# A change to a kernel

A Trainium2 kernel in raw Bass. Each change is traced through the code before it is run; then its result is given, and at the end why.

## The inputs

From the reference program:

~~~python
D_MODEL = 1024
BATCH = 1
SEQ = 256
DEPTH = 2
GRID_W = 64
CTX_LEN = 256
HEAD_DIM = 64
GROUP_HEADS = 4
GROUP_WIDTH = GROUP_HEADS * HEAD_DIM
N_MIXERS = 4
MIX_WIDTH = N_MIXERS * GROUP_WIDTH
SWA_KV_HEADS = 2
SWA_WINDOW = 128
SWA_BLOCK = 128
MLA_Q_RANK = 256
MLA_KV_RANK = 128
MLA_NOPE = 64
MLA_ROPE = 32
MLA_V = 64
DIFF_QK = 32
DIFF_V = 64
NA_KH = 8
NA_KW = 16
N_GROUPS = 4
EXPERTS_PER_GROUP = 8
N_EXPERTS = N_GROUPS * EXPERTS_PER_GROUP
EXPERT_HIDDEN = 256
TOP_K_IN_GROUP = 2
Q_BLOCK = 128
ROPE_BASE = 10000.0
NORM_EPS = 1e-5
NEG_INF = -1e30
DN_ALPHA = (2 * DEPTH) ** 0.25
DN_BETA = (8 * DEPTH) ** -0.25
SWA_SCALE = HEAD_DIM ** -0.5
MLA_SCALE = (MLA_NOPE + MLA_ROPE) ** -0.5
DIFF_SCALE = DIFF_QK ** -0.5
NA_SCALE = HEAD_DIM ** -0.5
D_IN = sum(IN_SPLITS)
IN_CUTS = tuple(int(v) for v in np.cumsum(IN_SPLITS)[:-1])
kernel_name = 'hymba_style_hybrid_dit_block'
~~~

The reference program's inputs, by name, type and shape:

~~~text
x: float32 [1, 256, 1024]
c: float32 [1, 1024]
ctx: float32 [1, 256, 1024]
c_ctx: float32 [1024]
w_mod: float32 [2, 1024, 6144]
b_mod: float32 [2, 6144]
w_in: float32 [2, 1024, 2464]
attn_sink: float32 [2, 4]
mla_q_norm: float32 [2, 256]
w_uq: float32 [2, 256, 384]
mla_kv_norm: float32 [2, 128]
w_ukv: float32 [2, 128, 512]
lam_q1: float32 [2, 32]
lam_k1: float32 [2, 32]
lam_q2: float32 [2, 32]
lam_k2: float32 [2, 32]
diff_subln: float32 [2, 64]
na_rpb: float32 [2, 4, 15, 31]
w_out: float32 [2, 1024, 1024]
ln1_g: float32 [2, 1024]
ln1_b: float32 [2, 1024]
w_group: float32 [2, 1024, 4]
b_group: float32 [2, 4]
w_router: float32 [2, 1024, 32]
b_router: float32 [2, 32]
w_gate: float32 [2, 4, 8, 1024, 256]
w_up: float32 [2, 4, 8, 1024, 256]
w_down: float32 [2, 4, 8, 256, 1024]
ln2_g: float32 [2, 1024]
ln2_b: float32 [2, 1024]
~~~

## The kernel

This version passes the check below. Parts that the changes do not touch are left out, as marked.

~~~python
import math
from contextlib import ExitStack
import concourse.bass as bass
from concourse import mybir
P = 128
D = 1024
KD = D // P
SEQ = 256
CTX = 256
TOK = SEQ + CTX
DEPTH = 2
D_IN = 2464
GRID_W = 64
NE = 32
FH = 256
ALPHA = (2 * DEPTH) ** 0.25
EPS = 1e-5
NEG = -1e30
F32 = mybir.dt.float32
BF16 = mybir.dt.bfloat16
ALU = mybir.AluOpType
ACT = mybir.ActivationFunctionType
AX = mybir.AxisListType.X
CH = 64
C_ID, C_P16, C_P8, C_BLK = 0, 128, 256, 384
C_COS64, C_SIN64, C_COS32, C_SIN32 = 512, 768, 1024, 1280
C_SWA, C_NA = 1536, 2048
C_IOTA = 2560
C_UP = C_IOTA + 16
C_UPX = C_UP + P
C_UP64 = C_UPX + 65
C_THR = C_UP64 + 32
C_SLOT = C_THR + 8
C_ALL = C_SLOT + CH
V_MOD, V_LN1G, V_LN1B, V_LN2G, V_LN2B, V_QN, V_KVN, V_SUB, V_C, V_CC = 0, 48, 56, 64, 72, 80, 82, 83, 84, 92
R_SINK, R_LAM, R_RB = 0, 4, 132
R_ALL = 168
SH1, SC1, G1, SH2, SC2, G2 = 0, 8, 16, 24, 32, 40
MOD_COLS = 768
MOD_J = MOD_COLS // P
IN_PARTS = [(0, 512), (512, 416), (928, 768), (1696, 768)]
SLOT = 6144
SLOTS = 3
EXTRA = SLOTS
CHUNKS = [NE + 2 * TOK // CH, NE + 2 * SEQ // CH]
T_FIRST, T_ALL, T_N = 0, NE, NE + 1
def load_plan():
    plan = [("mod", 0, c) for c in range(3)] + [("in", 0, c) for c in range(4)]
    plan += [("mod", 0, c) for c in range(3, 8)] + [("mod", 1, c) for c in range(8)]
    experts = [e for e in range(NE) if e != EXTRA]
    plan += [("out", 0, c) for c in range(2)] + [("exp", 0, e) for e in experts]
    plan += [("in", 1, c) for c in range(4)] + [("out", 1, c) for c in range(2)] + [("exp", 1, e) for e in experts]
    return plan
PLAN = load_plan()
INDEX = {w: i for i, w in enumerate(PLAN)}
DMAS = {"mod": 1, "in": 1, "out": 1, "exp": 2}
def arrival(i):
    return i % SLOTS, 16 * sum(DMAS[PLAN[j][0]] for j in range(i % SLOTS, i + 1, SLOTS))
def gate_arrival(i):
    return 16 * sum(PLAN[j][0] == "exp" for j in range(i % SLOTS, i + 1, SLOTS))
def attention_units(l):
    def of(mixer):
        return [[(mixer, h, qt, 0 if qt < 2 else 2) for h in (2 * pair, 2 * pair + 1)]
                for pair in range(2) for qt in range(4 if l == 0 else 2)]
    pairs = [p for both in zip(of("a"), of("c")) for p in both] + of("b") + of("d")
    return [u for p in pairs for u in p]
GROUPS = [
# ... lines 68 to 75 left out
ROPED = ("qa", "ka", "kr", "qd", "kd", "mq")
BY_ACT = ROPED + ("ssq", "sskv", "qn")
LAST_OF_PART = {("va", 0): 0, ("kr", 0): 1, ("vd", 1): 2, ("vn", 1): 3}
PART_OF = {"qa": 0, "ka": 0, "va": 0, "pq": 1, "pkv": 1, "kr": 1, "qd": 2, "kd": 2, "vd": 2, "qn": 3, "kn": 3, "vn": 3}
NACT = [sum(n in BY_ACT for n, _ in GROUPS[:g + 1]) for g in range(len(GROUPS))]
NDVE = [sum(n not in BY_ACT for n, _ in GROUPS[:g + 1]) for g in range(len(GROUPS))]
ROPES = [g for g, (n, _) in enumerate(GROUPS) if n in ROPED]
GI = {g: i for i, g in enumerate(GROUPS)}
SCALE = {"qa": 64 ** -0.5, "ka": 1.0, "kr": 1.0, "qd": 32 ** -0.5, "kd": 1.0, "mq": 96 ** -0.5, "qn": 64 ** -0.5}
PROJ_BANKS = 4
RING = 16
def build(nc, x, ctx_in, w_mod, w_in, w_uq, w_ukv, w_out, w_route, w_gate, w_up, w_down, vecs, rows, bias_na, consts, out):
    with ExitStack() as st:
        def sb(name, shape):
            return st.enter_context(nc.sbuf_tensor(name, shape, F32))
        def sem(name):
            return st.enter_context(nc.semaphore(name))
        def per_layer(name):
            return [sem(f"{name}_{l}") for l in range(DEPTH)]
        TQ = [TOK, SEQ]
# ... lines 96 to 103 left out
        def part(o, *dims):
            n = math.prod(dims)
            v = region[:, o:o + n]
            if len(dims) == 1:
                return v
            return v.rearrange("p (a b) -> p a b", a=dims[0])
        QM = part(0, 4, TOK)
        KM = part(2048, 4, TOK)
        QA = part(4096, 2, TOK)
        KA = part(5120, TOK)
        QDf = part(5632, 2, TOK)
        KDf = part(6656, 2, TOK)
        QN = part(7680, 2, TOK)
        KN = part(8704, 2, TOK)
        V = part(9728, 4, 896)
        VOFF = {"a": 0, "c": 128, "d": 384, "b": 640}
        cst = sb("cst", [P, C_ALL])
# ... lines 121 to 124 left out
        tab = st.enter_context(nc.sbuf_tensor("tab", [P, DEPTH, 65], mybir.dt.int32))
        pos = st.enter_context(nc.sbuf_tensor("pos", [P, DEPTH, 8], mybir.dt.int32))
        gate = sb("gate", [P, DEPTH, 8])
# ... lines 128 to 134 left out
        ones = sb("ones", [P, P])
# ... lines 136 to 148 left out
        rt = part(1536, 4, 104)
        lg = part(1952, 4, 36)
        oh = [part(2096 + 128 * i, 4, NE) for i in range(3)]
        posp = part(2480, 4, NE)
        nch = part(2608, 8)
        nrep = part(2616, P)
# ... lines 155 to 164 left out
        def hpart(i, q):
            return hparts[:, i, q // 2, (q % 2) * 512:(q % 2 + 1) * 512]
        def first_left(l, q):
            return 4 * TQ[0] // P * l + max(1, 2 * q)
        def split_done(l, q):
            return 4 * TQ[0] // P * l + min(2 * q + 3, 4 * TQ[l] // P)
# ... lines 171 to 181 left out
        bank = [st.enter_context(nc.psum_tensor(f"bank{i}", [P, 512], F32)) for i in range(8)]
# ... lines 183 to 232 left out
        s_rexpd = sem("s_rexpd")
# ... lines 234 to 261 left out
        s_dch = sem("s_dch")
# ... lines 263 to 265 left out
        slot_outs = nc.dram_tensor("slot_outs", (CHUNKS[0] * CH, D), F32, kind="Internal").ap()
# ... lines 267 to 275 left out
        def dest(name, i):
            return {"qa": lambda: QA[:, i, :], "ka": lambda: KA[:, :], "qd": lambda: QDf[:, i, :], "kd": lambda: KDf[:, i, :],
                    "qn": lambda: QN[:, i, :], "kn": lambda: KN[:, i, :], "mq": lambda: QM[:, i, :],
                    "kr": lambda: KM[:, 0, :]}[name]()
        def width(l, name):
            return TQ[l] if name in ("qa", "qd", "qn", "mq", "ssq") or name == "pq" else TOK
        def released(i):
            kind, l, c = PLAN[i]
            if kind == "mod":
                return s_mod, 8 * l + c + 1
            if kind == "in":
                return s_grp[l], GI[[g for g, p in LAST_OF_PART.items() if p == c][0]] + 1
            if kind == "out":
                return s_y[l], 4 * (c + 1)
            raise ValueError(kind)
        def mod_bank(i):
            return bank[6 + i % 2] if i < 3 else bank[7]
        @block.sync
        def _(sp):
# ... lines 295 to 318 left out
            while i < len(PLAN):
# ... lines 320 to 329 left out
                    def next_expert(e, back, slot, gate_here):
                        done = sp.value_load(tab[0:1, l, bass.ds(e - (back - 1), 1)], min_val=1, max_val=CHUNKS[l])
                        sp.wait_ge(s_dn[l], done)
                        load("exp", l, e, slot, gate_here)
# ... lines 334 to 347 left out
                if i >= SLOTS:
                    okind, ol, oc = PLAN[i - SLOTS]
                    if okind == "exp":
                        done = sp.value_load(tab[0:1, ol, oc + 1:oc + 2], min_val=1, max_val=CHUNKS[ol])
                        sp.wait_ge(s_dn[ol], done)
                        if oc == NE - 1:
                            for t in range(TQ[ol] // P):
                                sp.wait_ge(s_gat[t], 32 * (ol + 1))
# ... lines 356 to 364 left out
        def _(pool):
            nc.gpsimd.memset(cT[:, :, :], 0.0)
            nc.gpsimd.memset(onesD[:, :], 1.0 / D)
            nc.gpsimd.memset(epst[:, :], EPS)
            nc.gpsimd.memset(ones[:, :], 1.0).then_inc(s_ones, 1)
            pool.wait_ge(s_small, 16 * 4)
            for l in range(DEPTH):
# ... lines 372 to 374 left out
                for h in range(4):
                    nc.gpsimd.tensor_tensor(biasm[:, h, :, :], biasm[:, h, :, :],
                                            cst[:, C_NA:C_NA + 512].rearrange("p (a k) -> p a k", a=2), ALU.add).then_inc(s_biasm[l], 1)
                if TQ[l] > SEQ:
                    for m in range(KD):
                        pool.wait_ge(ln["x"], KD * 2 * l + m + 1)
                        nc.gpsimd.tensor_scalar(hT[:, m, SEQ:TOK], xT[:, m, SEQ:TOK], modT1[:, l, SC2 + m, 1:2],
                                                modT[:, l, SH2 + m, 1:2], ALU.mult, ALU.add).then_inc(s_h2p[l], 1)
                nt = TQ[l] // P
                for q in range(2 * nt + 1):
# ... lines 385 to 393 left out
                pool.sem_inc(s_yfree[l], 1)
                total = pool.value_load(tab[0:1, l, T_ALL:T_ALL + 1], min_val=NE, max_val=CHUNKS[l])
                with pool.Fori(0, total) as g:
                    pool.wait_ge(s_yev[l], g + 1)
# ... lines 398 to 401 left out
                for t in range(nt):
                    for a, y in ((0, y1), (1, y2)):
                        pool.indirect_dma_start(out=y[:, t, :], out_offset=None, in_=slot_outs[:, :],
                                                in_offset=bass.IndirectOffsetOnAxis(ap=pos[:, l, 4 * a + t:4 * a + t + 1], axis=0)).then_inc(s_gat[t], 16)
        @block.scalar
        def _(act):
            chain = [0]
            def link(ins):
                chain[0] += 1
                ins.then_inc(s_ach, 1)
                act.wait_ge(s_ach, chain[0])
            act.dma_start(cst[:, :], consts[:, :]).then_inc(s_small, 16)
            act.dma_start(vrow[:, :, :], vecs.rearrange("l p n -> p l n")).then_inc(s_small, 16)
            act.dma_start(rowv[:, :, :], rows.rearrange("l p n -> p l n")).then_inc(s_small, 16)
            act.dma_start(wr[:, :, :, :].rearrange("p l k n -> p (l k) n"),
                          w_route.rearrange("l (k p) n -> p (l k) n", p=P)).then_inc(s_small, 16)
            def small_weights(l):
                act.dma_start(wuq[:, :, :], w_uq[l].rearrange("(k p) n -> p k n", p=P)).then_inc(s_wqkv[l], 16)
                act.dma_start(wukv[:, :], w_ukv[l]).then_inc(s_wqkv[l], 16)
            def small_bias(l):
                act.dma_start(biasm[:, :, :, :].rearrange("p h a k -> p (h a) k"),
                              bias_na[l].rearrange("h (a p) k -> p (h a) k", p=P)).then_inc(s_bias[l], 16)
# ... lines 424 to 445 left out
            def gated(l, m, src, chunk):
                ins = act.activation(zT[:, m, 0:SEQ], src[:, 0:SEQ], ACT.Copy, scale=modT[:, l, chunk + m, 0:1])
                if TQ[l] > SEQ:
                    ins = act.activation(zT[:, m, SEQ:TOK], src[:, SEQ:TOK], ACT.Copy, scale=modT[:, l, chunk + m, 1:2])
                return ins
            for l in range(DEPTH):
# ... lines 452 to 481 left out
                if l == 0:
                    act.dma_start(slot_outs.rearrange("(p a) (c n) -> p (a c) n", p=P, n=P),
                                  onesD[:, :].unsqueeze(1).to_broadcast([P, CHUNKS[0] * CH // P * KD, P])).then_inc(s_fill, 16)
                act.wait_ge(s_grp[l], len(GROUPS))
                for v in range(len(units[l]) + 2):
# ... lines 487 to 526 left out
                def router_exp(j):
                    act.wait_ge(s_rexp, 2 * l + j + 1)
                    c0, c1 = (0, 4) if j == 0 else (100, 101)
                    act.activation(rt[:, 0:nn, c0:c1], rt[:, 0:nn, c0:c1], ACT.Exp).then_inc(s_rexpd, 1)
                for q in range(2 * nn + 1):
                    if q in (2 * nn - 4, 2 * nn - 2):
# ... lines 533 to 542 left out
                act.wait_ge(s_tab, l + 1)
                total = act.value_load(tab[0:1, l, T_ALL:T_ALL + 1], min_val=NE, max_val=CHUNKS[l])
                with act.Fori(0, total) as g:
                    act.wait_ge(s_hg[l], g + 1)
# ... lines 547 to 558 left out
        def _(dve):
            chain = [0]
            def link(ins):
                chain[0] += 1
                ins.then_inc(s_dch, 1)
                dve.wait_ge(s_dch, chain[0])
# ... lines 565 to 569 left out
            for l in range(DEPTH):
                lam = rowv[:, l, R_LAM:R_LAM + 128].rearrange("p (a b n) -> p a b n", a=2, b=2)
                link(vec.tensor_tensor(lamt[:, :, :], lam[:, :, 0, :], lam[:, :, 1, :], ALU.mult))
                vec.tensor_reduce(lams[:, 2 * l:2 * l + 2], lamt[:, :, :], AX, ALU.add).then_inc(s_lamp, 1)
                dve.wait_ge(s_lamp, l + 1)
                vec.tensor_scalar(nsink[:, l, :], rowv[:, l, R_SINK:R_SINK + 4], -1.0, None, ALU.mult)
            dve.wait_ge(s_lame, 1)
            dve.wait_ge(s_colv, 2)
            for l in range(DEPTH):
                lam_init = 0.8 - 0.6 * math.exp(-0.3 * l)
                link(vec.tensor_tensor(nlam[:, l:l + 1], lams[:, 2 * l + 1:2 * l + 2], lams[:, 2 * l:2 * l + 1], ALU.subtract))
                link(vec.tensor_scalar(nlam[:, l:l + 1], nlam[:, l:l + 1], -lam_init, None, ALU.add))
                link(vec.tensor_scalar(subg[:, l:l + 1], colv[:, l, V_SUB:V_SUB + 1], 1.0 - lam_init, None, ALU.mult))
            for k in range(KD):
                dve.wait_ge(s_tp, k + 1)
                vec.tensor_copy(xT[:, k, :], bank[2 + k % 2][:, :]).then_inc(s_xT, 1)
            def mod_rows(l, c):
                dve.wait_ge(s_mod, 8 * l + c + 1)
                vec.tensor_copy(mrow[:, :], mod_bank(8 * l + c)[0:96, 0:256]).then_inc(s_mrow, 1)
            def mod_columns(l, c):
                dve.wait_ge(s_mtr, 8 * l + c + 1)
                src = mod_bank(8 * l + c)[:, 256:448].rearrange("p (h j n) -> p j h n", h=2, j=3)
                cols = slice(c * MOD_J, (c + 1) * MOD_J)
                bias = colv[:, l, cols].rearrange("p (j h) -> p j h", h=2)
                for a in range(2):
                    vec.tensor_tensor(modT[:, l, cols, a].rearrange("p (j h) -> p j h", h=2), src[:, :, :, a], bias, ALU.add)
                    ins = vec.scalar_tensor_tensor(modT1[:, l, cols, a].rearrange("p (j h) -> p j h", h=2), src[:, :, :, a], 1.0, bias,
                                                   ALU.add, ALU.add)
                ins.then_inc(s_modT, 1)
            for c in range(3):
                mod_rows(0, c)
                mod_columns(0, c)
            def layer_norm_dve(l, w):
                i0 = 2 * l + w
                n = TQ[l]
                for m in range(KD):
                    if w == 0:
                        dve.wait_ge(s_yg[l], m + 1)
                    else:
                        dve.wait_ge(s_yh[l], KD * (n // SEQ - 1) + m + 1)
                    vec.scalar_tensor_tensor(zT[:, m, 0:n], xT[:, m, 0:n], ALPHA, zT[:, m, 0:n], ALU.mult, ALU.add).then_inc(ln["z"], 1)
                dve.wait_ge(ln["mean"], i0 + 1)
                for m in range(KD):
                    dve.wait_ge(ln["z"], KD * i0 + m + 1)
                    vec.tensor_tensor(zT[:, m, 0:n], zT[:, m, 0:n], bank[4][:, 0:n], ALU.subtract).then_inc(ln["cent"], 1)
                dve.wait_ge(ln["std"], i0 + 1)
                link(vec.reciprocal(rstd[:, 0:n], rstd[:, 0:n]))
                for m in range(KD):
                    vec.tensor_tensor(zT[:, m, 0:n], zT[:, m, 0:n], rstd[:, 0:n], ALU.mult).then_inc(ln["zn"], 1)
            for l in range(DEPTH):
                n = TQ[l]
# ... lines 621 to 626 left out
                for m in range(KD):
                    vec.tensor_scalar(hT[:, m, 0:SEQ], xT[:, m, 0:SEQ], modT1[:, l, SC1 + m, 0:1],
                                      modT[:, l, SH1 + m, 0:1], ALU.mult, ALU.add).then_inc(s_h1d[l], 1)
                def rope(r):
                    g = ROPES[r]
# ... lines 632 to 635 left out
                    dve.wait_ge(s_perm[l], r + 1)
                    vec.tensor_tensor(ropet[lo:hi, r % 2, :], bank[4 + r % 2][lo:hi, 0:SEQ], cst[lo:hi, sin:sin + SEQ], ALU.mult)
                    link(vec.tensor_tensor(d, d, cst[lo:hi, cos:cos + SEQ], ALU.mult))
                    vec.tensor_tensor(d, d, ropet[lo:hi, r % 2, :], ALU.add).then_inc(s_rope[l], 1)
                    if name == "kr":
                        dve.wait_ge(s_rope[l], r + 1)
# ... lines 642 to 644 left out
                for g, (name, i) in enumerate(GROUPS):
                    if (name, i) == ("mq", 0):
                        for j in range(2):
                            w = TOK if j else n
                            dve.wait_ge(s_eva[l], NACT[GI[("sskv" if j else "ssq", 0)]])
                            link(vec.reciprocal(prstd[:, j, 0:w], prstd[:, j, 0:w]))
                        for j in range(3):
                            w = TOK if j == 2 else n
                            col = V_KVN if j == 2 else V_QN + j
                            vec.scalar_tensor_tensor(praw[:, j, 0:w], praw[:, j, 0:w], colv[:, l, col:col + 1],
                                                     prstd[:, 1 if j == 2 else 0, 0:w], ALU.mult, ALU.mult).then_inc(s_pn[l], 1)
                    if name not in BY_ACT:
                        dve.wait_ge(s_grp[l], g + 1)
# ... lines 658 to 677 left out
                def normalise_c(j):
                    dve.wait_ge(s_cstd, 3 * l + 3)
                    link(vec.reciprocal(sqr[:, j, 0:n], sqr[:, j, 0:n]))
                    vec.scalar_tensor_tensor(attnT[:, 4 + j, 0:n], attnT[:, 4 + j, 0:n], subg[:, l:l + 1], sqr[:, j, 0:n],
                                             ALU.mult, ALU.mult).then_inc(s_cn, 1)
                uf = first[l]
                vof = [v for v in range(len(units[l])) for _ in range(uf[v + 1] - uf[v])]
                mods = [(0, c) for c in range(3, 8)] + [(1, c) for c in range(8)] if l == 0 else []
                for v in range(len(units[l]) + 4):
                    if v < len(units[l]):
                        mixer, h, qt, k0 = units[l][v]
                        for u in range(uf[v], uf[v + 1]):
                            dve.wait_ge(s_S[l], u + 1)
                            ins = vec.tensor_reduce(nmx[:, u % RING:u % RING + 1], bank[u % 3][:, k0 * P:TOK], AX, ALU.max, negate=True)
                            if mixer == "a":
                                link(ins)
                                ins = vec.tensor_tensor(nmx[:, u % RING:u % RING + 1], nmx[:, u % RING:u % RING + 1], nsink[:, l, h:h + 1], ALU.min)
                            ins.then_inc(s_nm[l], 1)
                    if 1 <= v <= len(units[l]):
                        mixer, h, qt, k0 = units[l][v - 1]
                        for u in range(uf[v - 1], uf[v]):
                            dve.wait_ge(s_exp[l], u + 1)
                            if mixer == "a":
                                link(vec.tensor_tensor(rsum[:, u % RING:u % RING + 1], rsum[:, u % RING:u % RING + 1], esk[:, u % RING:u % RING + 1], ALU.add))
                            link(vec.reciprocal(rinv[:, u % RING:u % RING + 1], rsum[:, u % RING:u % RING + 1]))
                            r = rinv[:, u % RING:u % RING + 1]
                            own = Pr[:, u % 4, k0 * P:TOK]
                            if mixer == "c" and u == uf[v] - 1:
                                link(vec.tensor_scalar(r, r, nlam[:, l:l + 1], None, ALU.mult))
                                one = Pr[:, (u - 1) % 4, k0 * P:TOK]
                                ins = vec.scalar_tensor_tensor(one, own, r, one, ALU.mult, ALU.add)
                            else:
                                ins = vec.tensor_scalar(own, own, r, None, ALU.mult)
                            ins.then_inc(s_norm[l], 1)
                            if mixer == "c" and u < uf[v] - 1:
# ... lines 713 to 718 left out
                        vec.tensor_copy(attnT[:, ch, qt * P:(qt + 1) * P], bank[5 + p % 2][:, 0:P]).then_inc(s_att[l], 1)
                    if mods and v % 4 == 3:
                        mod_rows(*mods[0])
                    if mods and v % 4 == 0 and v:
                        mod_columns(*mods.pop(0))
                    if v == len(units[l]) - 1:
                        normalise_c(0)
                assert not mods
                normalise_c(1)
                layer_norm_dve(l, 0)
                for m in range(KD):
                    dve.wait_ge(ln["x"], KD * 2 * l + m + 1)
                    vec.tensor_scalar(hT[:, m, 0:SEQ], xT[:, m, 0:SEQ], modT1[:, l, SC2 + m, 0:1],
                                      modT[:, l, SH2 + m, 0:1], ALU.mult, ALU.add).then_inc(s_h2d[l], 1)
                dve.wait_ge(s_lg[l], 1)
                for t in range(nt):
                    vec.tensor_tensor(lg[:, t, :], bank[4 + t][:, 0:36], rowv[:, l, R_RB:R_RB + 36], ALU.add).then_inc(s_dch, 1)
                    chain[0] += 1
                dve.wait_ge(s_dch, chain[0])
                def col(i):
                    return rt[:, 0:nt, i:i + 1]
                def bc(i, k):
                    return rt[:, 0:nt, i:i + 1].to_broadcast([P, nt, k])
                def first_max(src, k, m, one):
                    iota = cst[:, C_IOTA:C_IOTA + k]
                    link(vec.tensor_reduce(col(m), src, AX, ALU.max))
                    link(vec.tensor_tensor(rt[:, 0:nt, one:one + k], src, bc(m, k), ALU.is_equal))
                    link(vec.tensor_tensor(rt[:, 0:nt, one:one + k], rt[:, 0:nt, one:one + k],
                                           iota.unsqueeze(1).to_broadcast([P, nt, k]), ALU.mult))
                    link(vec.tensor_reduce(col(99), rt[:, 0:nt, one:one + k], AX, ALU.max))
                    link(vec.tensor_tensor(rt[:, 0:nt, one:one + k], rt[:, 0:nt, one:one + k], bc(99, k), ALU.is_equal))
                first_max(lg[:, 0:nt, 0:4], 4, 96, 8)
                vec.tensor_tensor(rt[:, 0:nt, 0:4], lg[:, 0:nt, 0:4], bc(96, 4), ALU.subtract).then_inc(s_rexp, 1)
                for t in range(nt):
                    prod = rt[:, t, 64:96].rearrange("p (g e) -> p g e", g=4)
                    one = rt[:, t, 8:12].unsqueeze(2).to_broadcast([P, 4, 8])
                    ins = vec.tensor_tensor(prod, lg[:, t, 4:36].rearrange("p (g e) -> p g e", g=4), one, ALU.mult)
                link(ins)
                for t in range(nt):
                    ins = vec.tensor_reduce(rt[:, t, 24:32], rt[:, t, 64:96].rearrange("p (g e) -> p e g", g=4), AX, ALU.add)
                link(ins)
                first_max(rt[:, 0:nt, 24:32], 8, 97, 40)
                link(vec.scalar_tensor_tensor(rt[:, 0:nt, 32:40], rt[:, 0:nt, 40:48], NEG, rt[:, 0:nt, 24:32], ALU.mult, ALU.add))
                first_max(rt[:, 0:nt, 32:40], 8, 98, 48)
                vec.tensor_tensor(col(100), col(98), col(97), ALU.subtract).then_inc(s_rexp, 1)
                dve.wait_ge(s_rexpd, 2 * l + 2)
                link(vec.tensor_reduce(col(101), rt[:, 0:nt, 0:4], AX, ALU.add))
                link(vec.reciprocal(col(101), col(101)))
                link(vec.tensor_scalar(col(102), col(100), 1.0, None, ALU.add))
                link(vec.reciprocal(col(102), col(102)))
                link(vec.tensor_tensor(col(102), col(102), col(101), ALU.mult))
                link(vec.tensor_tensor(col(103), col(102), col(100), ALU.mult))
                for a in range(2):
                    vec.tensor_copy(gate[:, l, 4 * a:4 * a + nt], rt[:, 0:nt, 102 + a])
                for a in range(2):
                    for t in range(nt):
                        ins = vec.tensor_tensor(oh[a][:, t, :].rearrange("p (g e) -> p g e", g=4),
                                                rt[:, t, 8:12].unsqueeze(2).to_broadcast([P, 4, 8]),
                                                rt[:, t, 40 + 8 * a:48 + 8 * a].unsqueeze(1).to_broadcast([P, 4, 8]), ALU.mult)
                link(ins)
                vec.tensor_tensor(oh[2][:, 0:nt, :], oh[0][:, 0:nt, :], oh[1][:, 0:nt, :], ALU.add).then_inc(s_mask, 1)
                dve.wait_ge(s_cnt, l + 1)
                link(vec.tensor_copy(nch[0:NE, 0:1], bank[5][0:NE, 0:1]))
                link(vec.tensor_tensor(rt[0:NE, 0, 56:64], cst[0:NE, C_THR:C_THR + 8], nch[0:NE, 0:1].to_broadcast([NE, 8]), ALU.is_lt))
                link(vec.tensor_reduce(nch[0:NE, 1:2], rt[0:NE, 0, 56:64], AX, ALU.add))
                vec.tensor_scalar(nrep[0:NE, :], ones[0:NE, :], nch[0:NE, 1:2], None, ALU.mult).then_inc(s_nch, 1)
                dve.wait_ge(s_pos, l + 1)
                src = bank[6][:, 0:NE * nt].rearrange("p (t e) -> p t e", t=nt)
                for a in range(2):
                    ins = vec.tensor_tensor(oh[a][:, 0:nt, :], oh[a][:, 0:nt, :], src, ALU.mult)
                link(ins)
                for a in range(2):
                    ins = vec.tensor_reduce(posp[:, 0:nt, a:a + 1], oh[a][:, 0:nt, :], AX, ALU.add)
                link(ins)
                for a in range(2):
                    vec.tensor_copy(pos[:, l, 4 * a:4 * a + nt], posp[:, 0:nt, a])
                vec.tensor_copy(tab[:, l, :], bank[7][:, 0:65]).then_inc(s_tab, 1)
                dve.wait_ge(s_tab, l + 1)
                total = dve.value_load(tab[0:1, l, T_ALL:T_ALL + 1], min_val=NE, max_val=CHUNKS[l])
                def picks(chunk_done):
                    for t in range(nt):
                        ins = vec.tensor_scalar(pick2[:, t, :], cst[:, C_SLOT:C_SLOT + CH], prel[:, 4 + t:5 + t], None, ALU.is_equal)
                    ins.then_inc(s_prel[l], 1)
                    dve.wait_ge(s_prel[l], chunk_done * 2 + 1)
                    for t in range(nt):
                        ins = vec.scalar_tensor_tensor(pick[:, t, :], cst[:, C_SLOT:C_SLOT + CH], prel[:, t:t + 1], pick2[:, t, :],
                                                       ALU.is_equal, ALU.add)
                    ins.then_inc(s_pick[l], 1)
                    dve.wait_ge(s_pick[l], chunk_done + 1)
                    vec.tensor_scalar(prel[:, :], prel[:, :], float(-CH), None, ALU.add).then_inc(s_prel[l], 1)
                    dve.wait_ge(s_prel[l], chunk_done * 2 + 2)
                for a in range(2):
                    ins = vec.tensor_copy(prel[:, 4 * a:4 * a + nt], posp[:, 0:nt, a])
                    if nt < 4:
                        vec.memset(prel[:, 4 * a + nt:4 * a + 4], 0.0)
                link(ins)
                picks(0)
                dve.wait_ge(s_xt[l], 1)
                vec.tensor_copy(xcols[:, :, :].rearrange("p k c -> p (k c)"), bank[0][:, :]).then_inc(s_xc[l], 1)
                picks(1)
                with dve.Fori(0, total) as g:
                    dve.wait_ge(s_sg[l], g + 1)
                    vec.tensor_tensor(hid[:, :], sg[:, :], bank[1][:, P:2 * P], ALU.mult).then_inc(s_hid[l], 1)
                    dve.wait_ge(s_ht[l], g + 1)
                    vec.tensor_copy(hidT[:, :], bank[2][:, 0:P]).then_inc(s_hte[l], 1)
                    dve.wait_ge(s_xt[l], g + 2)
                    vec.tensor_copy(xcols[:, :, :].rearrange("p k c -> p (k c)"), bank[0][:, :]).then_inc(s_xc[l], 1)
                    picks(g + 2)
                for t in range(nt):
                    dve.wait_ge(s_gat[t], 32 * (l + 1))
                    link(vec.tensor_scalar(y1[:, t, :], y1[:, t, :], gate[:, l, t:t + 1], None, ALU.mult))
                    vec.scalar_tensor_tensor(y1[:, t, :], y2[:, t, :], gate[:, l, 4 + t:5 + t], y1[:, t, :], ALU.mult, ALU.add).then_inc(s_cmb[l], 1)
                layer_norm_dve(l, 1)
            for t in range(2):
                for j in range(4):
                    q = 4 * t + j
                    dve.wait_ge(s_ot, q + 1)
                    vec.tensor_copy(xin[:, t, 256 * j:256 * (j + 1)], bank[q % 2][:, 0:256]).then_inc(s_oe, 1)
        @block.tensor
        def _(pe):
            mm = nc.tensor.matmul
            pe.wait_ge(s_small, 64)
            for l in range(DEPTH):
                nc.tensor.transpose(bank[l][:, 0:P], vrow[:, l, :], ident).then_inc(s_vt, 1)
            pe.wait_ge(s_xin, 32)
            for k in range(KD):
                if k >= 2:
                    pe.wait_ge(s_xT, k - 1)
                for t in range(4):
                    ins = nc.tensor.transpose(bank[2 + k % 2][:, t * P:(t + 1) * P], xin[:, t, k * P:(k + 1) * P], ident)
                ins.then_inc(s_tp, 1)
            def arrived(i):
                s, n = arrival(i)
                pe.wait_ge(w_here[s], n)
                return slots[:, s, :]
            def modulation(l, c):
                w = arrived(INDEX["mod", l, c]).rearrange("p (k n) -> p k n", k=KD)
                if 8 * l + c >= 3:
                    pe.wait_ge(s_modT, 8 * l + c)
                elif c == 2:
                    pe.wait_ge(s_modT, 1)
                for k in range(KD):
                    for j in range(3):
                        ins = mm(mod_bank(8 * l + c)[32 * j:32 * (j + 1), 0:256], cT[:, k, :], w[:, k, 256 * j:256 * (j + 1)],
                                 start=(k == 0), stop=(k == KD - 1))
                ins.then_inc(s_mod, 1)
            def modulation_columns(l, c):
                pe.wait_ge(s_mrow, 8 * l + c + 1)
                for h in range(2):
                    ins = nc.tensor.transpose(mod_bank(8 * l + c)[:, 256 + 96 * h:256 + 96 * (h + 1)], mrow[:, h * P:(h + 1) * P],
                                              ident[0:96, 0:96])
                ins.then_inc(s_mtr, 1)
            def keep_warm(count, columns=512):
                for _ in range(count):
                    mm(bank[6][:, 0:columns], onesD[:, :], cst[:, 0:columns], start=True, stop=True)
            def mean_pe(l, w, m):
                pe.wait_ge(ln["z"], KD * (2 * l + w) + m + 1)
                return mm(bank[4][:, 0:TQ[l]], onesD[:, :], zT[:, m, 0:TQ[l]], start=(m == 0), stop=(m == KD - 1))
            def layer_norm_pe(l, w):
                i0 = 2 * l + w
                n = TQ[l]
                mean_pe(l, w, KD - 2)
                mean_pe(l, w, KD - 1).then_inc(ln["mean"], 1)
                for m in range(KD):
                    pe.wait_ge(ln["sq"], KD * i0 + m + 1)
                    mm(bank[5][:, 0:n], ones[:, :], sqr[:, m % 2, 0:n], start=(m == 0), stop=(m == KD - 1)).then_inc(ln["sqs"], 1)
                keep_warm(4 * n // TOK)
                for m in range(KD):
                    pe.wait_ge(ln["zn"], KD * i0 + m + 1)
                    keep_warm(1, n // 2)
            def projection(l, g, w):
                name, i = GROUPS[g]
                o = bank[g % PROJ_BANKS]
                n = width(l, name)
                def features(lhs, out, rhs_n):
                    for k in range(KD):
                        ins = mm(out, lhs(k), hT[:, k, 0:rhs_n], start=(k == 0), stop=(k == KD - 1))
                    return ins
                def tokens(c0, nc_, tiles):
                    for a, t in enumerate(tiles):
                        for k in range(KD):
                            ins = mm(o[:, a * nc_:(a + 1) * nc_], hT[:, k, t * P:(t + 1) * P], w[:, k, c0:c0 + nc_],
                                     start=(k == 0), stop=(k == KD - 1))
                    return ins
# ... lines 903 to 918 left out
                if name == "ssq":
                    mm(o[:, 0:n], ones[:, :], psq[:, 0, 0:n], start=True, stop=False)
                    return mm(o[:, 0:n], ones[:, :], psq[:, 1, 0:n], start=False, stop=True)
                if name == "sskv":
                    return mm(o[:, :], ones[:, :], psq[:, 2, :], start=True, stop=True)
                if name == "mk":
                    return mm(o[0:64, :], wukv[:, i * P:i * P + 64], praw[:, 2, :], start=True, stop=True)
                if name == "mv":
                    for a in range(2):
                        t = 2 * i + a
                        ins = mm(o[:, a * 256:(a + 1) * 256], praw[:, 2, t * P:(t + 1) * P],
                                 wukv[:, :].rearrange("p (h a c) -> p h a c", h=4, a=2)[:, :, 1, :], start=True, stop=True)
                    return ins
                mm(o[0:96, 0:n], wuq[:, 0, 96 * i:96 * (i + 1)], praw[:, 0, 0:n], start=True, stop=False)
                return mm(o[0:96, 0:n], wuq[:, 1, 96 * i:96 * (i + 1)], praw[:, 1, 0:n], start=False, stop=True)
            def permute(l, r):
                g = ROPES[r]
                name, i = GROUPS[g]
                lo, hi = (64, 96) if name in ("kr", "mq") else (0, 128)
                c = C_P16 if name in ("qa", "ka") else C_P8
                pe.wait_ge(s_eva[l], NACT[g])
                if r >= 2:
                    pe.wait_ge(s_rope[l], r - 1)
                mm(bank[4 + r % 2][lo:hi, 0:SEQ], cst[lo:hi, c + lo:c + hi], dest(name, i)[lo:hi, 0:SEQ],
                   start=True, stop=True).then_inc(s_perm[l], 1)
            pe.wait_ge(s_cT, 1)
            pe.wait_ge(s_ones, 1)
# ... lines 946 to 948 left out
            for l in range(DEPTH):
# ... lines 950 to 952 left out
                pe.wait_ge(s_h1d[l], KD)
                part = None
                done = 0
                for g, (name, i) in enumerate(GROUPS):
                    if PART_OF.get(name) is not None and PART_OF[name] != part:
                        part = PART_OF[name]
                        w = arrived(INDEX["in", l, part])[:, 0:KD * IN_PARTS[part][1]].rearrange("p (k n) -> p k n", k=KD)
# ... lines 960 to 981 left out
                for v in range(len(units[l]) + 4):
                    if v < len(units[l]):
                        mixer, h, qt, k0 = units[l][v]
                        q = slice(qt * P, (qt + 1) * P)
                        for u in range(uf[v], uf[v + 1]):
# ... lines 987 to 1001 left out
                            more = mixer in "ad" and k0 == 0
                            ins = mm(bank[u % 3][:, k0 * P:TOK], qs, ks, start=True, stop=not more)
                            if more:
                                if mixer == "a":
                                    extra = cst[:, C_SWA + SEQ * qt:C_SWA + SEQ * (qt + 1)]
                                else:
                                    pe.wait_ge(s_biasm[l], 4)
                                    extra = biasm[:, h, qt, :]
                                ins = mm(bank[u % 3][:, 0:SEQ], ident, extra, start=False, stop=True)
                            ins.then_inc(s_S[l], 1)
                    if 2 <= v < len(units[l]) + 2:
# ... lines 1013 to 1024 left out
                    if v >= 4 and v % 2 == 0:
# ... lines 1026 to 1030 left out
                        for kt in range(k0, 4):
                            for i in range(2):
                                c0 = VOFF[mixer] + 64 * (h // 2 if mixer == "a" else h + i)
                                ins = mm(bank[5 + p % 2][64 * i:64 * (i + 1), 0:P], V[:, kt, c0:c0 + 64],
                                         PTs[:, (2 * p + i) % 3, kt * P:(kt + 1) * P], start=(kt == k0), stop=(kt == 3))
                        ins.then_inc(s_O[l], 1)
                    if mods and v % 4 == 3:
                        modulation(*mods[0])
                    if mods and v % 4 == 0 and v:
                        modulation_columns(*mods.pop(0))
                    step = v - (len(units[l]) - 8)
                    if step in (1, 4):
                        j = step // 4
                        pe.wait_ge(s_csq, 2 * l + j + 1)
                        if j == 0:
                            pe.wait_ge(s_modT, 16)
                        else:
                            pe.wait_ge(s_cstd, 3 * l + 1)
                        mm(bank[7][:, 0:n], cst[:, C_BLK:C_BLK + P], sqr[:, j, 0:n], start=True, stop=True).then_inc(s_css, 1)
                pe.wait_ge(s_att[l], 3 * len(units[l]) // 8)
                for m in range(KD):
                    w = arrived(INDEX["out", l, m // 4])[:, 0:KD * 512].rearrange("p (k n) -> p k n", k=KD)
                    if m >= 4:
                        pe.wait_ge(s_yg[l], m - 3)
                    for k in (0, 1, 2, 3, 4, 6, 7, 5):
                        if m == 0 and k in (4, 5):
                            pe.wait_ge(s_cn, 2 * l + k - 3)
                        if m == 0 and k == 6:
                            pe.wait_ge(s_att[l], len(units[l]) // 2)
                        ins = mm(bank[m % 4][:, 0:n], w[:, k, (m % 4) * P:(m % 4 + 1) * P], attnT[:, k, 0:n],
                                 start=(k == 0), stop=(k == 5))
                    ins.then_inc(s_y[l], 1)
                    if m >= 2:
                        mean_pe(l, 0, m - 2)
                layer_norm_pe(l, 0)
                for k in range(KD):
                    pe.wait_ge(s_h2d[l], k + 1)
                    if n > SEQ:
                        pe.wait_ge(s_h2p[l], k + 1)
                    for t in range(nt):
                        ins = mm(bank[4 + t][:, 0:36], hT[:, k, t * P:(t + 1) * P], wr[:, l, k, :], start=(k == 0), stop=(k == KD - 1))
                ins.then_inc(s_lg[l], 1)
                for q in range(2 * nt):
                    if q >= 4:
                        pe.wait_ge(s_toke[l], q - 3)
                    for a in range(4):
                        ins = nc.tensor.transpose(bank[q % 4][:, a * P:(a + 1) * P], hT[:, 4 * (q % 2) + a, (q // 2) * P:(q // 2 + 1) * P], ident)
                    ins.then_inc(s_tok[l], 1)
                pe.wait_ge(s_mask, l + 1)
                for t in range(nt):
                    ins = mm(bank[5][0:NE, 0:P], oh[2][:, t, :], ones[:, :], start=(t == 0), stop=(t == nt - 1))
                ins.then_inc(s_cnt, 1)
                keep_warm(2)
                pe.wait_ge(s_nch, l + 1)
                for t in range(nt):
                    o = bank[6][:, NE * t:NE * (t + 1)]
                    mm(o, cst[:, C_UP:C_UP + P], oh[2][:, t, :], start=True, stop=False)
                    for b in range(t):
                        mm(o, ones[:, :], oh[2][:, b, :], start=False, stop=False)
                    mm(o, nrep[0:NE, :], cst[0:NE, C_UP64:C_UP64 + NE], start=False, stop=True)
                mm(bank[7][:, 0:65], nrep[0:NE, :], cst[0:NE, C_UPX:C_UPX + 65], start=True, stop=True).then_inc(s_pos, 1)
                def columns(k0, k1):
                    for k in range(k0, k1):
                        for t in range(nt):
                            for i in range(3):
                                ins = mm(bank[0][:, k * CH:(k + 1) * CH], hparts[:, i, t, k * P:(k + 1) * P], pick[:, t, :],
                                         start=(t == 0 and i == 0), stop=(t == nt - 1 and i == 2))
                    return ins
                def expert(e, here, w, wd):
                    first_g = pe.value_load(tab[0:1, l, bass.ds(e + T_FIRST, 1)], min_val=0, max_val=CHUNKS[l])
                    count = pe.value_load(tab[0:1, l, bass.ds(e + T_N, 1)], min_val=1, max_val=1 + 2 * TOK // CH)
                    with pe.Fori(0, count) as j:
                        g = first_g + j
                        for s, value in here:
                            pe.wait_ge(s, value)
                        pe.wait_ge(s_xc[l], g + 1)
                        for k in range(KD):
                            for f in range(2):
                                ins = mm(bank[1][f * CH:(f + 1) * CH, 0:2 * P].rearrange("p (a f) -> p a f", a=2), xcols[:, k, :],
                                         w.rearrange("p (a k f) -> p a k f", a=2, k=KD)[:, :, k, f * P:(f + 1) * P],
                                         start=(k == 0), stop=(k == KD - 1))
                        ins.then_inc(s_hg[l], 1)
                        pe.wait_ge(s_pick[l], g + 2)
                        columns(0, 6)
                        pe.wait_ge(s_hid[l], g + 1)
                        nc.tensor.transpose(bank[2][:, 0:P], hid[:, :], ident).then_inc(s_ht[l], 1)
                        columns(6, KD).then_inc(s_xt[l], 1)
                        pe.wait_ge(s_hte[l], g + 1)
                        for f in range(2):
                            for c in range(2):
                                ins = mm(bank[3][c * CH:(c + 1) * CH, :], hidT[:, f * CH:(f + 1) * CH], wd[:, f * D + c * 512:f * D + (c + 1) * 512],
                                         start=(f == 0), stop=(f == 1))
                        ins.then_inc(s_dn[l], 1)
                pe.wait_ge(s_tab, l + 1)
                keep_warm(1)
                pe.wait_ge(s_pch, split_done(l, 2 * nt - 1))
                pe.wait_ge(s_pick[l], 1)
                columns(0, KD).then_inc(s_xt[l], 1)
                keep_warm(1)
                def in_slot(e, n, r0=None):
                    slot, all_here = arrival(n)
                    here = [(w_here[slot], all_here), (g_here[slot], gate_arrival(n))]
                    if r0 is not None:
                        here = [(w_here[slot], r0 * (16 * DMAS["exp"]) + all_here), (g_here[slot], r0 * 16 + gate_arrival(n))]
                    expert(e, here, slots[:, slot, 0:4096], slots[:, slot, 4096:6144])
# ... lines 1136 to 1138 left out
                e1 = EXTRA + 1
                rounds = (NE - e1) // SLOTS
                with pe.Fori(0, rounds) as r0:
                    for a in range(SLOTS):
                        in_slot(r0 * SLOTS + (e1 + a), INDEX["exp", l, e1 + a], r0)
                for e in range(e1 + SLOTS * rounds, NE):
                    in_slot(e, INDEX["exp", l, e])
                for h in range(n // SEQ):
# ... lines 1147 to 1165 left out
def shape_constants():
# ... lines 1167 to 1171 left out
    c[p, C_P8 + (p ^ 8)] = 1
    c[:, C_BLK:C_BLK + P] = (p[:, None] // 64 == p[None] // 64) / 64.0
    t = np.arange(SEQ)
    for width, o_cos, o_sin in ((64, C_COS64, C_SIN64), (32, C_COS32, C_SIN32)):
        r, half = width // 2, width // 4
        inv = (np.float32(10000.0) ** (-np.arange(half, dtype=np.float32) / np.float32(half))).astype(np.float32)
        d = p % width
        pos = np.where((d < r)[:, None], (t // GRID_W)[None], (t % GRID_W)[None]).astype(np.float32)
        ang = pos * inv[d % half][:, None]
        c[:, o_cos:o_cos + SEQ] = np.cos(ang)
        c[:, o_sin:o_sin + SEQ] = np.sin(ang) * np.where(d % r < half, -1.0, 1.0)[:, None]
    q = np.arange(SEQ).reshape(2, P).T[:, :, None]
    k = t[None, None, :]
    c[:, C_SWA:C_SWA + 512] = np.where(np.abs(k - q) <= 128, 0, NEG).reshape(P, 512)
    start = np.clip(q % GRID_W - 8, 0, GRID_W - 16)
    c[:, C_NA:C_NA + 512] = np.where((k % GRID_W >= start) & (k % GRID_W < start + 16), 0, NEG).reshape(P, 512)
    c[:, C_IOTA:C_IOTA + 16] = 16 - np.arange(16)
    c[:, C_UP:C_UP + P] = p[:, None] < p[None]
    e = np.arange(NE)
    c[0:NE, C_UPX:C_UPX + NE + 1] = e[:, None] < np.arange(NE + 1)[None]
    c[0:NE, C_UPX + T_N:C_UPX + T_N + NE] = np.eye(NE)
    c[0:NE, C_UP64:C_UP64 + NE] = CH * (e[:, None] < e[None])
    c[:, C_THR:C_THR + 8] = [-1] + [CH * a for a in range(1, 8)]
    c[:, C_SLOT:C_SLOT + CH] = np.arange(CH)
    return c
def kernel(**inputs):
# ... lines 1198 to 1201 left out
    def r128(v):
        return v.reshape(DEPTH, -1, P)
# ... lines 1204 to 1207 left out
    rows = np.concatenate([a["attn_sink"], a["lam_q1"], a["lam_k1"], a["lam_q2"], a["lam_k2"], a["b_group"], a["b_router"]], -1)
    rows = np.ascontiguousarray(np.broadcast_to(rows[:, None, :], (DEPTH, P, R_ALL)))
    w = a["w_in"]
    w_in = np.concatenate([w[:, :, 0:64], w[:, :, 128:192], w[:, :, 64:128], w[:, :, 192:]], -1)
    t = np.arange(SEQ)
    row_off = (t[None] // GRID_W) - (t[:, None] // GRID_W) + 7
    col_off = np.clip((t[None] % GRID_W) - (t[:, None] % GRID_W) + 15, 0, 30)
    bias = a["na_rpb"][:, :, row_off, col_off]
    ins = {
# ... lines 1217 to 1220 left out
    }
    nc = bacc.Bacc("TRN2", target_bir_lowering=False, num_devices=1)
    arrays, args = {}, []
    for name, v in ins.items():
        v = np.ascontiguousarray(v)
        arrays[f"in_{name}"] = v
        args.append(nc.dram_tensor(f"in_{name}", v.shape, mybir.dt.from_np(v.dtype), kind="ExternalInput").ap())
    args.append(nc.dram_tensor("out_0", (1, SEQ, D), F32, kind="ExternalOutput").ap())
# ... lines 1229 to 1232 left out
~~~

## The check

Each version is built for the chip and then run in the instruction-level simulator with its race detector on. The run must end, and the outputs must be finite and agree with the reference within bounds. A version can fail by a data race, a semaphore race, a deadlock, NaN or inf, wrong values, a read of memory that it has not written, or a refusal by the build. The simulator fills memory that was never written with NaN and refuses most reads of bytes that still belong to an earlier tile.

## Change 1, to the kernel above

~~~diff
--- before.py
+++ after.py
@@ -761,15 +761,6 @@
                 link(vec.scalar_tensor_tensor(rt[:, 0:nt, 32:40], rt[:, 0:nt, 40:48], NEG, rt[:, 0:nt, 24:32], ALU.mult, ALU.add))
                 first_max(rt[:, 0:nt, 32:40], 8, 98, 48)
                 vec.tensor_tensor(col(100), col(98), col(97), ALU.subtract).then_inc(s_rexp, 1)
-                dve.wait_ge(s_rexpd, 2 * l + 2)
-                link(vec.tensor_reduce(col(101), rt[:, 0:nt, 0:4], AX, ALU.add))
-                link(vec.reciprocal(col(101), col(101)))
-                link(vec.tensor_scalar(col(102), col(100), 1.0, None, ALU.add))
-                link(vec.reciprocal(col(102), col(102)))
-                link(vec.tensor_tensor(col(102), col(102), col(101), ALU.mult))
-                link(vec.tensor_tensor(col(103), col(102), col(100), ALU.mult))
-                for a in range(2):
-                    vec.tensor_copy(gate[:, l, 4 * a:4 * a + nt], rt[:, 0:nt, 102 + a])
                 for a in range(2):
                     for t in range(nt):
                         ins = vec.tensor_tensor(oh[a][:, t, :].rearrange("p (g e) -> p g e", g=4),
@@ -824,6 +815,15 @@
                     dve.wait_ge(s_xt[l], g + 2)
                     vec.tensor_copy(xcols[:, :, :].rearrange("p k c -> p (k c)"), bank[0][:, :]).then_inc(s_xc[l], 1)
                     picks(g + 2)
+                dve.wait_ge(s_rexpd, 2 * l + 2)
+                link(vec.tensor_reduce(col(101), rt[:, 0:nt, 0:4], AX, ALU.add))
+                link(vec.reciprocal(col(101), col(101)))
+                link(vec.tensor_scalar(col(102), col(100), 1.0, None, ALU.add))
+                link(vec.reciprocal(col(102), col(102)))
+                link(vec.tensor_tensor(col(102), col(102), col(101), ALU.mult))
+                link(vec.tensor_tensor(col(103), col(102), col(100), ALU.mult))
+                for a in range(2):
+                    vec.tensor_copy(gate[:, l, 4 * a:4 * a + nt], rt[:, 0:nt, 102 + a])
                 for t in range(nt):
                     dve.wait_ge(s_gat[t], 32 * (l + 1))
                     link(vec.tensor_scalar(y1[:, t, :], y1[:, t, :], gate[:, l, t:t + 1], None, ALU.mult))
@@ -1082,12 +1082,11 @@
                 ins.then_inc(s_cnt, 1)
                 keep_warm(2)
                 pe.wait_ge(s_nch, l + 1)
-                for t in range(nt):
-                    o = bank[6][:, NE * t:NE * (t + 1)]
-                    mm(o, cst[:, C_UP:C_UP + P], oh[2][:, t, :], start=True, stop=False)
-                    for b in range(t):
-                        mm(o, ones[:, :], oh[2][:, b, :], start=False, stop=False)
-                    mm(o, nrep[0:NE, :], cst[0:NE, C_UP64:C_UP64 + NE], start=False, stop=True)
+                o = bank[6][:, 0:NE * nt].rearrange("p (t e) -> p t e", t=nt)
+                mm(o, cst[:, C_UP:C_UP + P], oh[2][:, 0:nt, :], start=True, stop=False)
+                for b in range(nt - 1):
+                    mm(o[:, b + 1:nt, :], ones[:, :], oh[2][:, b, :].unsqueeze(1).to_broadcast([P, nt - 1 - b, NE]), start=False, stop=False)
+                mm(o, nrep[0:NE, :], cst[0:NE, C_UP64:C_UP64 + NE].unsqueeze(1).to_broadcast([NE, nt, NE]), start=False, stop=True)
                 mm(bank[7][:, 0:65], nrep[0:NE, :], cst[0:NE, C_UPX:C_UPX + 65], start=True, stop=True).then_inc(s_pos, 1)
                 def columns(k0, k1):
                     for k in range(k0, k1):
~~~

### Trace

1. The diff, hunk by hunk.
 - DVE hunk 1 removes `dve.wait_ge(s_rexpd, 2 * l + 2)`, five links' worth of gate arithmetic on `rt` columns 100 to 103 plus a first reduce into 101, and the two copies into `gate[:, l, ...]`.
 - DVE hunk 2 puts the same block after `dve.Fori(0, total)`, directly before the combine loop over `y1`, `y2`.
 - PE hunk replaces per-tile groups in `bank[6][:, NE*t:NE*(t+1)]` by one group over columns 0 to 32·nt, with broadcast moving operands.

2. Early site without the wait. Does later DVE code need what the wait ordered? ACT's `router_exp` rewrites `rt` columns 0:4 and 100:101. The DVE code that follows reads 8:12 and 40:56 and writes `rt[0:NE, 0, 56:64]`; it touches none of 0:4 or 100. The source of `oh[1]`, columns 48:56, ends in a link inside `first_max`. Nothing there depended on `s_rexpd`.

3. Do columns 96 to 103 survive until the new site? Printed DVE writes between the two sites to `rt` are only 56:64. For l=0, nt=4, `rt` spans region 1536 to 1952; `lg`, `oh`, `posp`, `nch`, `nrep` begin at 1952 and above. Buffers named in lines 155 to 164 and 171 to 181 (among the latter `y1` and `y2`) are left out, so an overlap with them cannot be settled here.

4. `s_rexpd` count: one increment per `router_exp`, two per layer. At l=0 the moved wait asks 2, at l=1 it asks 4. ACT does the exps before its own expert loop on `s_rexp`, which DVE still raises to 2l+2 through `col(100)`. The call sites are partly in left-out lines, but they did not change, and no printed ACT step waits on `gate`. No deadlock follows from this move.

5. PE hunk, l=0, nt=4. The first matmul has `start=True` and covers columns 0:128 of `bank[6]`. b=0 adds `oh[2][:,0]` to tiles 1:4, b=1 tile 1 to tiles 2:4, b=2 tile 2 to tile 3. The last adds the expert base to all four. Tile 3 thus gets UP·oh[3] + ones·(oh[0]+oh[1]+oh[2]) + base, equal to the old sum. At nt=2 only b=0 runs, on tile 1.

6. Is that accumulation sound? The Trainium skill's PSUM page says `first_mm` clears written bits across the whole bank and quadrants, and later matmuls add where the bit is set. Every later column was written by the first matmul, so each adds. Output is 128 fp32 columns, inside one bank. Operand shapes agree: [128,3,32] against [128,3,32] for b=0, [32,4,32] for the base. Steps of 0 lie in a free dimension, and multi-dimension moving and output patterns already appear in the `bank[1]` matmul. `oh[2]` is covered by `s_mask`, `nrep` by `s_nch`. `s_pos` is on the last matmul, after all of these in PE order, where matmuls complete in order. DVE's view of `bank[6]` is unchanged.

7. The moved block's internal order: each of the six arithmetic operations is linked, so the two copies `vec.tensor_copy(gate[:, l, 4 * a:4 * a + nt], rt[:, 0:nt, 102 + a])` read finished columns. The copies themselves carry no increment.

8. Who orders `gate` before its reader? The next lines are `dve.wait_ge(s_gat[t], 32 * (l + 1))` and `link(vec.tensor_scalar(y1[:, t, :], y1[:, t, :], gate[:, l, t:t + 1], ...))`. At l=0, t=0 the wait asks 32, supplied by pool's two gathers. Pool issues those from `slot_outs` and `pos` after its own loop; no printed increment from the gate copies reaches pool. So the wait can be met while a copy is in flight. The old site had links such as the `oh` one after the copies; that cover left with the move.

9. Does DVE queue order suffice? The skill's VectorE page says its drain does not make a same-engine read-after-write safe, naming a per-partition scalar operand read stale. It also says one intervening DVE operation removed the staleness on silicon, and the a=1 copy does stand between for `gate[:, 0, 0:1]`. That is a measurement of values, not a semaphore order. The kernel waits on printed dependent pairs like `chain`. So the t=0 read of `gate[:, l, 0:1]` is unordered with the a=0 copy. The read of `gate[:, l, 4]` follows the link on `tensor_scalar`, a later instruction on the same queue, which covers it and all t≥1.

10. Weighing: the PE rewrite computes the same positions. The unordered write and read of `gate` at t=0 of layer 0 is present on every schedule by dependence, even where the value would arrive in time. The forecast is a data race reported on `gate`; the unseen placement of `y1`/`y2` over `rt` could only add a second race.

Verdict before the run: it fails with a data race (chance of passing: 12 in 100).

### Result

The version failed with a data race.

~~~text
RaceCondition: Single-core race (core 0)
READ(gate) without proper synchronization with prior op WRITE(gate) which is DVE instruction #1025, but this READ is only synchronized with DVE instructions through #1024.
Prior Instruction I-3010 : DVE TensorCopy wait:S[s_dch]>=188 out=[dt.float32@gate_set:[[16, 128], [1, 4]]] in=[dt.float32@region_set+1638:[[13312, 128], [104, 4]]] 
Current Instruction I-3013 : DVE TensorScalarPtr wait:S[s_gat0]>=32 out=[dt.float32@hT_set:[[4096, 128], [1, 1024]]] in=[dt.float32@hT_set:[[4096, 128], [1, 1024]], dt.float32@gate_set:[[16, 128], [1, 1]]] op0=AluOpType.mult reverse0=False op1=AluOpType.bypass reverse1=False apply_transpose=False is_tensor_scalar_addr=False is_scalar_tensor_tensor=False is_tensor_tensor_scan=False negate_second_output=False  update:S[s_dch]++1
~~~

## Trying a fix

Step 9 found this: I-3010, DVE #1025, is the `a=0` copy (`region_set+1638` is 1536 + 102), and I-3013, ordered only through #1024, reads `gate` after `s_gat0>=32` alone. The repair must put a DVE completion wait after both copies.

~~~diff
--- before.py
+++ after.py
@@ -824,5 +824,6 @@
                 link(vec.tensor_tensor(col(103), col(102), col(100), ALU.mult))
                 for a in range(2):
-                    vec.tensor_copy(gate[:, l, 4 * a:4 * a + nt], rt[:, 0:nt, 102 + a])
+                    ins = vec.tensor_copy(gate[:, l, 4 * a:4 * a + nt], rt[:, 0:nt, 102 + a])
+                link(ins)
                 for t in range(nt):
                     dve.wait_ge(s_gat[t], 32 * (l + 1))
~~~

The link on the `a=1` copy makes DVE wait until that copy is done, and the `a=0` copy before it on the same queue, so both reads of `gate` are ordered. `chain` and `s_dch` each rise by one per layer, and no loop repeats the link. The remaining risks are wrong values, from a left-out buffer over `rt` columns 96 to 103 or from the merged `bank[6]` group, which this first message could hide. Chance of passing: 88 in 100.

The patched version passed the check.

The run confirms that the patched version passes with the moved block and the merged `bank[6]` group both kept, so neither wrong value that the forecast left open appeared; it was not run on a chip. The patch cures the fault: `link(ins)` orders both copies before the first read of `gate`. The demand above for a wait after both copies was stricter than the rule: a link on the `a=0` copy alone would have ordered the first read, and the link on the `tensor_scalar` already covered the `a=1` copy before `gate[:, l, 4:5]` is read. It gives up no part of the change, and DVE now waits there for its own last copy. The printed code shows no second place to mend.

## Why change 1 failed

The deciding rule, from the message and the code, is that queue order alone does not order a DVE read after a DVE write. Before the change the copies stood ahead of the `oh` products, whose `link(ins)` and many later DVE waits covered them. The VectorE page's measurement with one intervening operation fits the `a=1` copy, so harm on a chip is unclear.

The trace in hindsight. The forecast was right. Steps 8 and 9 decided it, and both hold: `s_gat` carries no increment from the copies, and the queue is no fence.

The recount holds: six linked operations, `s_rexpd` targets 2 and 4, 16 + 16 = 32 on `s_gat[0]` for layer 0, 128 columns in `bank[6]`.

Step 3, and step 10's "could only add a second race", rest on left-out buffer placement. The message puts the t=0 slice of `y1` in `hT_set`, not in the region that holds `rt`. The patched version still has the moved block at its new place and passed, so the check finds no race or wrong value from an overlap there.

To carry over. When a block of VectorE code is moved, check that its last unlinked writes still have a DVE semaphore wait or an explicit drain between them and their first reader on VectorE; a wait on another engine's gathers does not supply it unless those gathers themselves wait for the writes.
